# A change to a kernel

A Trainium2 kernel in Tile. Each change is traced through the code before it is run; then its result is given, and at the end why.

## The inputs

From the reference program:

~~~python
D_MODEL = 1024
BATCH = 1
SEQ = 1024
DEPTH = 2
GRID_W = 64
CTX_LEN = 256
N_MIXERS = 2
N_ATTN_LAYERS = (DEPTH + N_MIXERS - 1) // N_MIXERS
N_LRU_LAYERS = DEPTH // N_MIXERS
HEAD_DIM = 64
N_HEADS = D_MODEL // HEAD_DIM
N_KV_HEADS = 4
GQA_GROUP = N_HEADS // N_KV_HEADS
WINDOW = 128
BLOCK = 128
ROPE_BASE = 10000.0
D_RNN = 1280
LRU_BLOCK_W = 256
N_LRU_BLOCKS = D_RNN // LRU_BLOCK_W
CONV_W = 4
CONV_LEFT = 2
LRU_C = 8.0
D_FF = 4 * D_MODEL
N_MOD = 6
EPS = 1e-6
NEG_INF = -1e30
kernel_name = 'hybrid_swa_rglru_diffusion_block'
_drawn_inputs = setup_inputs
def setup_inputs(seed: int = 0) -> dict:
    key = jax.random.key(seed)
    ks = jax.random.split(key, 24)
    f32 = jnp.float32
    nrm = lambda k, shape, s: jax.random.normal(k, shape, f32) * s
    nqkv = (N_HEADS + 2 * N_KV_HEADS) * HEAD_DIM
    u = jax.random.uniform(ks[20], (N_LRU_LAYERS, 2, D_RNN), f32, 0.9, 0.999)
    s = u ** (1.0 / LRU_C)
    lam = jnp.log(s) - jnp.log1p(-s)
    return {
        'x': nrm(ks[0], (BATCH, SEQ, D_MODEL), 1.0),
        'c': nrm(ks[1], (BATCH, D_MODEL), 1.0),
        'ctx': nrm(ks[2], (BATCH, CTX_LEN, D_MODEL), 1.0),
        'c_ctx': nrm(ks[3], (D_MODEL,), 1.0),
        'ada_w': nrm(ks[4], (DEPTH, D_MODEL, N_MOD * D_MODEL), 0.5 * D_MODEL ** -0.5),
        'ada_b': nrm(ks[5], (DEPTH, N_MOD * D_MODEL), 0.01),
        'norm_g': 1.0 + nrm(ks[6], (DEPTH, 4, D_MODEL), 0.05),
        'mlp_w1': nrm(ks[7], (DEPTH, D_MODEL, D_FF), D_MODEL ** -0.5),
        'mlp_w2': nrm(ks[8], (DEPTH, D_FF, D_MODEL), D_FF ** -0.5),
        'attn_w_qkv': nrm(ks[9], (N_ATTN_LAYERS, D_MODEL, nqkv), D_MODEL ** -0.5),
        'attn_w_o': nrm(ks[10], (N_ATTN_LAYERS, N_HEADS * HEAD_DIM, D_MODEL), (N_HEADS * HEAD_DIM) ** -0.5),
        'attn_sink': nrm(ks[11], (N_ATTN_LAYERS, N_HEADS), 0.5),
        'lru_w_in': nrm(ks[12], (N_LRU_LAYERS, D_MODEL, 2 * D_RNN), D_MODEL ** -0.5),
        'lru_conv_w': nrm(ks[13], (N_LRU_LAYERS, CONV_W, D_RNN), CONV_W ** -0.5),
        'lru_conv_b': nrm(ks[14], (N_LRU_LAYERS, D_RNN), 0.01),
        'lru_w_a': nrm(ks[15], (N_LRU_LAYERS, 2, N_LRU_BLOCKS, LRU_BLOCK_W, LRU_BLOCK_W), LRU_BLOCK_W ** -0.5),
        'lru_b_a': nrm(ks[16], (N_LRU_LAYERS, 2, D_RNN), 0.01),
        'lru_w_i': nrm(ks[17], (N_LRU_LAYERS, 2, N_LRU_BLOCKS, LRU_BLOCK_W, LRU_BLOCK_W), LRU_BLOCK_W ** -0.5),
        'lru_b_i': nrm(ks[18], (N_LRU_LAYERS, 2, D_RNN), 0.01),
        'lru_lam': lam,
        'lru_w_out': nrm(ks[19], (N_LRU_LAYERS, D_RNN, D_MODEL), D_RNN ** -0.5),
    }
def setup_inputs(seed=0):
    import zlib
    import numpy as np
    out = dict(_drawn_inputs(seed))
    spreads = {}
    factors = {'attn_sink': 8.0, 'lru_conv_b': 8.0, 'lru_w_a': 3.07, 'lru_b_a': 200.0, 'lru_b_i': 64.0}
    for name, (base, spread) in spreads.items():
        noise = np.random.default_rng([zlib.crc32(name.encode()), seed]).standard_normal(out[name].shape)
        drawn = base * np.exp(spread * noise) if base else spread * noise
        out[name] = __import__('jax').numpy.asarray(drawn.astype(out[name].dtype))
    for name, factor in factors.items():
        out[name] = (out[name] * factor).astype(out[name].dtype)
    return out
~~~

## The kernel

This version passes the check below. Parts that the changes do not touch are left out, as marked.

~~~python
import math
from contextlib import ExitStack
import numpy as np
import concourse.bass as bass
from concourse import mybir
F32 = mybir.dt.float32
F32R = mybir.dt.float32r
BF16 = mybir.dt.bfloat16
AF = mybir.ActivationFunctionType
ALU = mybir.AluOpType
AX = mybir.AxisListType
PSUM = bass.MemoryType.PSUM
DRAM = bass.MemoryType.DRAM
P = 128
D = 1024
KT = 8
NX = 8
NC = 2
NT = NX + NC
NFF = 32
NR = 10
NB = 5
EPS = 1e-6
NEG = -1e30
# ... lines 25 to 32 stand in the diff
        self.filler = iter(())
        self.nid = 0
    def name(self, s):
        self.nid += 1
        return f"{s}_{self.nid}"
    def fill(self, n=1):
        for _ in range(n):
            next(self.filler, None)
    def drain(self):
        for _ in self.filler:
            pass
    def raw(self, src, pool=None, tag="raw"):
        t = (pool or self.rawp).tile([P, 1024], F32, tag=tag, name=self.name("raw"))
        self.nc.sync.dma_start(out=t, in_=src)
        return t
    def wunit(self, src, pool=None, tag="w", hi="act"):
        nc = self.nc
        t = self.raw(src)
        hl = (pool or self.wp).tile([P, 2, 1024], F32R, tag=tag, name=self.name("w"))
        if hi == "act":
            nc.scalar.copy(out=hl[:, 0], in_=t)
        else:
            nc.vector.tensor_copy(hl[:, 0], t)
        nc.vector.tensor_tensor(out=hl[:, 1], in0=t, in1=hl[:, 0].bitcast(F32), op=ALU.subtract)
        return hl
    def mm3(self, o, lh, ll, rh, rl, start, stop):
        mm = self.nc.tensor.matmul
        mm(o, lhsT=lh, rhs=rh, start=start, stop=False)
        mm(o, lhsT=lh, rhs=rl, start=False, stop=False)
        mm(o, lhsT=ll, rhs=rh, start=False, stop=stop)
    def sumsq(self, x):
        ss = self.sm.tile([P, 1], F32, tag="ss", name=self.name("ss"))
        self.nc.scalar.activation(out=self.junk, in_=x, func=AF.Square, accum_out=ss)
        return ss
    def rstd(self, ss):
        nc = self.nc
        r = self.sm.tile([P, 1], F32, tag="rs", name=self.name("rs"))
# ... lines 70 to 76 stand in the diff
        st = 1 if g == 2 else 0
# ... lines 78 to 84 stand in the diff
        f = self.hf.tile([P, 512], F32, tag="hf", name=self.name("hf"))
        nc.vector.tensor_scalar(out=f[:, :T], in0=ph[:, :T], scalar1=gs, scalar2=sh, op0=ALU.mult, op1=ALU.add)
        eng = nc.gpsimd if lo == "pool" else nc.vector
        eng.tensor_tensor(out=h[:, 1], in0=f[:, :T], in1=h[:, 0].bitcast(F32), op=ALU.subtract)
        return h
    def ada_chunk(self, l, s, streams):
        nc = self.nc
        accs = [None, None]
        for k in range(KT):
            t = self.raw(self.A["ada_w"][l, k * P:(k + 1) * P, s * D:(s + 1) * D])
            for st in range(streams):
                if k == 0:
                    accs[st] = self.accp.tile([P, D], F32, tag="t4", name=self.name("acc"))
# ... lines 98 to 103 left out
        for st in range(streams):
# ... lines 105 to 107 left out
        pv = pa[:, 0:16].rearrange("p (f s) -> p f s", s=2)[:, :, 0:streams]
# ... lines 109 to 125 left out
    def gate_rows(self, l, s, streams):
        nc = self.nc
        for st in range(streams):
            pt = self.trp.tile([P, 512], F32, tag="tr", name=self.name("gt"))
# ... lines 130 to 133 left out
    def gate_tile(self, l, s, st, dst):
        row = self.g_d[l * 2 + (s == 5), st].rearrange("k p -> (k p)").unsqueeze(0)
        self.nc.sync.dma_start(out=dst, in_=row.broadcast_to([P, D]))
    def residual(self, y, G, x):
        nc = self.nc
        r = self.rstd(self.sumsq(y))
        nc.vector.scalar_tensor_tensor(out=y, in0=y, scalar=r, in1=G, op0=ALU.mult, op1=ALU.mult)
        nc.gpsimd.tensor_tensor(out=x[:, 0:384], in0=x[:, 0:384], in1=y[:, 0:384], op=ALU.add)
        nc.vector.tensor_tensor(out=x[:, 384:D], in0=x[:, 384:D], in1=y[:, 384:D], op=ALU.add)
    def residuals(self, ts, proj, ys, G, xs, put, norm):
# ... lines 144 to 170 stand in the diff
            self.nc.gpsimd.tensor_scalar(out=dst, in0=x, scalar1=r, scalar2=1.0, op0=ALU.mult, op1=ALU.mult)
        else:
            self.nc.vector.tensor_scalar(out=dst, in0=x, scalar1=r, scalar2=None, op0=ALU.mult)
    def hview(self, h, k, t, hl):
        g = 0 if t < 4 else (1 if t < 8 else 2)
        o = (t - GROUPS[g][0]) * P
        return h[k, g][:, hl, o:o + P]
    def run(self):
        tc, nc, A = self.tc, self.nc, self.A
        with ExitStack() as es:
# ... lines 181 to 184 left out
            self.rawp = en(tc.tile_pool(name="rawp", bufs=3))
            self.wp = en(tc.tile_pool(name="wp", bufs=4))
            self.trp = en(tc.tile_pool(name="trp", bufs=2, space=PSUM))
# ... lines 188 to 223 left out
            nc.vector.tensor_tensor(out=self.s2, in0=self.s2, in1=cc, op=ALU.mult)
            nc.vector.tensor_scalar(out=self.nsink, in0=self.sink, scalar1=-1.0, scalar2=None, op0=ALU.mult)
            self.attention_layer()
            self.lru_decay(v["lam"])
            if self.stop == "attn":
                return
# ... lines 230 to 262 stand in the diff
        a, b, z2, z = t
        nc.vector.tensor_scalar(out=a, in0=lam, scalar1=-1.0, scalar2=None, op0=ALU.mult)
        nc.vector.tensor_tensor(out=b, in0=a, in1=lam, op=ALU.max)
        nc.scalar.activation(out=z, in_=b, func=AF.Exp, scale=-1.0)
        nc.vector.tensor_scalar(out=b, in0=z, scalar1=2.0, scalar2=None, op0=ALU.add)
# ... lines 268 to 277 left out
        nc.vector.tensor_scalar(out=self.cn, in0=a, scalar1=-8.0, scalar2=None, op0=ALU.mult)
    def attention_layer(self):
        tc, nc, A = self.tc, self.nc, self.A
        with ExitStack() as e1:
            kvp = None
            with ExitStack() as e:
# ... lines 284 to 293 stand in the diff
                self.mm = en(tc.tile_pool(name="mm1", bufs=5, space=PSUM))
                self.pap = en(tc.tile_pool(name="pap", bufs=1, space=PSUM))
                rope = tab.tile([P, 2, NX, 64], F32, name="rope")
                xn = {}
                h = {}
                W = []
                with tc.tile_pool(name="xnp", bufs=10, side="right") as xnp, tc.tile_pool(name="raw0", bufs=4) as raw0:
                    def load_x(t):
                        xn[t] = xnp.tile([P, D], F32, tag="xn", name=f"xn{t}")
# ... lines 303 to 331 left out
                kvp = e1.enter_context(tc.tile_pool(name="kvp", bufs=1, side="right", reuse_waits="tile"))
                qt = en(tc.tile_pool(name="qt1", bufs=2))
                self.kT = kvp.tile([P, 4, 1280], F32R, name="kT")
                self.V = kvp.tile([P, NT, 4, 2, 64], F32R, name="V")
# ... lines 336 to 340 left out
                def gen():
                    for s in (2, 3, 4):
                        yield from self.ada_chunk(0, s, 2)
# ... lines 344 to 348 left out
                        ps = self.mm.tile([P, 512], F32, tag="mm", name=self.name("pq"))
# ... lines 350 to 397 left out
    def kv_out(self, qt, rope, ps, t):
# ... lines 399 to 407 left out
        nc.scalar.copy(out=khl[:, :, 0], in_=k3)
        nc.vector.tensor_tensor(out=khl[:, :, 1], in0=k3, in1=khl[:, :, 0].bitcast(F32), op=ALU.subtract)
        v3 = ps[:, 256:512].rearrange("p (g d) -> p g d", d=64)
        nc.scalar.copy(out=self.V[:, t, :, 0], in_=v3)
# ... lines 412 to 414 left out
            nc.tensor.transpose(tr[:, g * P:(g + 1) * P], kf[:, 512 + g * P:512 + (g + 1) * P], self.ident)
        nc.scalar.copy(out=self.kT[:, :, t * P:(t + 1) * P], in_=tr.rearrange("p (g n) -> p g n", g=4))
    def attention(self, e):
        tc, nc, A = self.tc, self.nc, self.A
        en = e.enter_context
        pool = lambda name, bufs, **kw: en(tc.tile_pool(name=name, bufs=bufs, reuse_waits="tile", **kw))
        wox = pool("wox", 4, side="right")
        self.gp = pool("gp", 2)
        qp = pool("qp", 2)
        qab = pool("qab", 2)
        pp = pool("pp", 8)
        ptp = pool("ptp", 3)
        op = pool("op", 2)
        oTp = pool("oTp", 8)
        self.xt = pool("xt", 3)
        sp = pool("sp", 2, space=PSUM)
        self.pvp = pool("pvp", 1, space=PSUM)
        self.mm = pool("mmA", 1, space=PSUM)
        self.ap = (qp, qab, pp, ptp, op, oTp, sp)
        Wo = []
        G = {}
        units = []
        cu = [(b, g) for b in range(NX, NT) for g in range(4)]
# ... lines 438 to 469 stand in the diff
        lo, hi = max(b - 1, 0), min(b + 1, NX - 1)
        return lo, hi, [8, 9] + list(range(lo, hi + 1))
    def attn_front(self, b, g, out):
        nc = self.nc
        mm = nc.tensor.matmul
        qp, qab, pp, ptp, op, oTp, sp = self.ap
# ... lines 476 to 481 left out
        nc.scalar.copy(out=qq[:, 0], in_=tr)
        nc.vector.tensor_tensor(out=qq[:, 1], in0=tr, in1=qq[:, 0].bitcast(F32), op=ALU.subtract)
        yield
        lo, hi, keys = self.attn_keys(b)
# ... lines 486 to 489 left out
        Ps = []
        for j in range(4):
            hd = g * 4 + j
            S = sp.tile([P, 1024], F32, tag="S", name=self.name("S"))
# ... lines 494 to 506 left out
            Pt = pp.tile([P, 640], F32, tag="P", name=self.name("P"))
# ... lines 508 to 510 left out
            if j % 2 == 1:
# ... lines 512 to 514 left out
                nc.vector.tensor_tensor(out=es[:, pr], in0=es[:, pr], in1=l[:, pr], op=ALU.add)
                nc.vector.reciprocal(out=es[:, pr], in_=es[:, pr])
                for i in (j - 1, j):
                    nc.gpsimd.tensor_scalar(out=Ps[i][:, :n], in0=Ps[i][:, :n], scalar1=es[:, i:i + 1], scalar2=1.0,
                                            op0=ALU.mult, op1=ALU.mult)
# ... lines 520 to 581 stand in the diff
            yield from self.ada_chunk(0, 5, 2)
            for s in (0, 1):
                yield from self.ada_chunk(1, s, 2)
            for s in (2, 3, 4, 5):
# ... lines 586 to 605 stand in the diff
        ps = self.mm.tile([P, 512], F32, tag="mm", name=self.name("pf"))
        w = W.rearrange("p a (k m) -> p a k m", k=KT)
        for k in range(KT):
            self.mm3(ps[:, :T], w[:, 0, k], w[:, 1, k], h[k, g][:, 0], h[k, g][:, 1], k == 0, k == KT - 1)
        return self.sqrelu(ps, T)
    def sqrelu(self, ps, T):
        nc = self.nc
        r = self.rp.tile([P, 512], F32, tag="r", name=self.name("r"))
        hid = (self.hidp if T == 512 else self.hid2p).tile([P, 2, T], F32R, tag="hid", name=self.name("hid"))
        nc.scalar.activation(out=r[:, :T], in_=ps[:, :T], func=AF.Relu)
        nc.scalar.activation(out=hid[:, 0], in_=r[:, :T], func=AF.Square)
# ... lines 617 to 623 stand in the diff
            ps = self.mm.tile([P, 512], F32, tag="mm", name=self.name("py"))
            for i, (z, W) in enumerate(ks):
# ... lines 626 to 636 stand in the diff
        ys = {}
        W1 = lambda m: self.wunit(A["w1"][l, m])
        W2 = lambda m: self.wunit(A["w2"][l, m])
        nxt = [W1(m) for m in range(F)]
# ... lines 641 to 653 stand in the diff
                    self.outproj([(hid[j, g], w2[j]) for j in range(F)], t, ys[t], c == 0)
                self.fill()
        self.drain()
# ... lines 657 to 748 stand in the diff
                t = up.tile([P, T], F32, tag="u", name=self.name("u"))
# ... lines 750 to 756 stand in the diff
        def gates(n, d, uh):
            W = self.wunit(A["wg"][n, d], hi="dve").rearrange("p e (a k j) -> p e a k j", a=2, k=2)
            ri = []
            for jt in range(2):
                t = rip.tile([P, 2, T], F32, tag="ri", name=self.name("ri"))
                for a in range(2):
                    for o, c in ((D, 256), (0, 512), (512, 512)):
                        ps = self.mm.tile([P, 512], F32, tag="mm", name=self.name("pg"))
# ... lines 765 to 772 left out
        def chain(n, d, ri, u):
            at = []
            for jt in range(2):
                cn = self.cn[:, d * NR + 2 * n + jt:d * NR + 2 * n + jt + 1]
                a = ap.tile([P, T], F32, tag="a", name=self.name("a"))
                r = ri[jt][:, 0]
# ... lines 779 to 785 stand in the diff
            yd = []
            for jt in range(2):
                r, b, a = ri[jt][:, 0], ri[jt][:, 1], at[jt]
                nc.scalar.activation(out=r, in_=r, func=AF.Sqrt, scale=-1.0)
                nc.vector.tensor_tensor(out=b, in0=b, in1=r, op=ALU.mult)
                cx = cp.tile([P, 256], F32, tag="cx", name=self.name("cx"))
                y = ydp.tile([P, D], F32, tag="yd", name=self.name("yd"))
# ... lines 793 to 798 left out
        def finish(n, y0, y1):
            zs = []
            for jt in range(2):
                ge = self.yp.tile([P, D], F32, tag="y", name=self.name("ge"))
                nc.sync.dma_start(out=ge, in_=self.ge_d[2 * n + jt])
                nc.gpsimd.tensor_tensor(out=y0[jt], in0=y0[jt], in1=y1[jt], op=ALU.add)
                nc.vector.tensor_tensor(out=ge, in0=ge, in1=y0[jt], op=ALU.mult)
                z = zp.tile([P, 2, D], F32R, tag="z", name=self.name("z"))
                nc.vector.tensor_copy(z[:, 0], ge)
                nc.gpsimd.tensor_tensor(out=z[:, 1], in0=ge, in1=z[:, 0].bitcast(F32), op=ALU.subtract)
                if "z" in self.dbg:
# ... lines 810 to 848 stand in the diff
    A = {}
    A["x"] = f(i["x"].reshape(NX, P, D))
    A["ctx"] = f(i["ctx"].reshape(NC, P, D))
    cc = np.stack([i["c"].reshape(KT, P).T, i["c_ctx"].reshape(KT, P).T], axis=2).reshape(P, 16)
    conv = np.concatenate([i["lru_conv_w"][0].reshape(4, NR, P), i["lru_conv_b"][0].reshape(1, NR, P)])
# ... lines 854 to 879 left out
def kernel(**inputs):
# ... lines 881 to 885 left out
    A = {k: nc.dram_tensor(f"in_{k}", a.shape, F32, kind="ExternalInput").ap() for k, a in arrays.items()}
# ... lines 887 to 891 left out
~~~

## The check

Each version is built for the chip and then run in the instruction-level simulator with its race detector on. The run must end, and the outputs must be finite and agree with the reference within bounds. A version can fail by a data race, a semaphore race, a deadlock, NaN or inf, wrong values, a read of memory that it has not written, or a refusal by the build. The simulator fills memory that was never written with NaN and refuses most reads of bytes that still belong to an earlier tile. Tile gives a tile its slot at its first write; tiles of one tag take their slots in the order in which the code first writes them, while other ready work may be reordered; a deadlock over slots is found when the kernel is built. The race detector takes semaphore waits and drains, with what follows from them, as order. Queue order serves between TensorE's matmuls and transposes, except in the row-tile case below; on another engine it does not order a compute instruction's write after an earlier compute instruction's read, whatever the distance. It also counts as data races, when nothing orders them, two engines on one PSUM bank and 32-partition quadrant, reads included; two matmuls from different row tiles of one tiling mode into one bank and quadrant; and two Pool instructions in which different Q7 cores both read or both write the same 16 partitions, the cores being counted from each operand's start partition. A wait on an engine's compute instruction covers its earlier compute instructions. Most reads of SBUF or PSUM bytes last written under another tensor's name are refused, padding included.

## Change 1, to the kernel above

~~~diff
--- before.py
+++ after.py
@@ -25,8 +25,7 @@
 GROUPS = ((0, 4), (4, 4), (8, 2))
 SMALL = dict(cc=16, ada_b=96, norm_g=64, conv=50, gate_b=40, lam=20, sink=16)
 class Body:
-    WOLAG = 500
-    PATTERN = "bfbfbfbfbbq"
+    ZONE = dict(x=1.0, c=0.5, q=0.75, S=(0.05, 0.22, 0.4, 0.57), t0=0.0, dt=0.17, lag=1.6, w0=1.3, dw=1 / 6)
     def __init__(self, tc, A, out, dbg=None, stop=None):
         self.tc, self.nc, self.A, self.out = tc, tc.nc, A, out
         self.dbg, self.stop = dbg or {}, stop
@@ -70,7 +69,7 @@
         nc.vector.tensor_scalar(out=r, in0=ss, scalar1=1.0 / D, scalar2=EPS, op0=ALU.mult, op1=ALU.add)
         nc.gpsimd.tensor_tensor(out=r, in0=r, in1=self.mhalf, op=ALU.pow)
         return r
-    def hgen_k(self, k, g, xn, l, s, hp, lo="pool"):
+    def hgen_k(self, k, g, xn, l, s, hp=None, lo="pool"):
         nc = self.nc
         t0, n = GROUPS[g]
         T = n * P
@@ -78,7 +77,7 @@
         ph = self.trp.tile([P, 512], F32, tag="tr", name=self.name("ph"))
         for j in range(n):
             nc.tensor.transpose(ph[:, j * P:(j + 1) * P], xn[t0 + j][:, k * P:(k + 1) * P], self.ident)
-        h = hp.tile([P, 2, T], F32R, tag="h" if n == 4 else "h2", name=self.name("h"))
+        h = (hp or self.hp)[g].tile([P, 2, T], F32R, tag="h", name=self.name("h"))
         gs = self.mod[:, l, s + 1, k, st:st + 1]
         sh = self.mod[:, l, s, k, st:st + 1]
         nc.scalar.activation(out=h[:, 0], in_=ph[:, :T], func=AF.Identity, scale=gs, bias=sh)
@@ -144,27 +143,26 @@
         nc = self.nc
         ts = list(ts)
         E = mybir.EngineType
-        r, rn = {}, {}
+        sy, sx, r = {}, {}, {}
         with self.tc.manual_schedule(engines={E.Activation, E.DVE, E.Pool}):
-            for i in range(len(ts) + 3):
-                at = lambda d: ts[i - d] if 0 <= i - d < len(ts) else None
-                t = at(0)
-                if t is not None:
-                    proj(t)
-                    r[t] = self.rstd(self.sumsq(ys[t]))
-                t = at(1)
-                if t is not None:
-                    y, x = ys[t], xs[t]
-                    nc.vector.scalar_tensor_tensor(out=y, in0=y, scalar=r[t], in1=G, op0=ALU.mult, op1=ALU.mult)
+            for i in range(len(ts) + 2):
+                cur, prv, old = (ts[i - d] if 0 <= i - d < len(ts) else None for d in range(3))
+                if prv is not None:
+                    r[prv] = self.rstd(sy[prv])
+                if old is not None and norm:
+                    rn = self.rstd(sx[old])
+                    nc.gpsimd.tensor_scalar(out=ys[old], in0=xs[old], scalar1=rn, scalar2=1.0, op0=ALU.mult, op1=ALU.mult)
+                if cur is not None:
+                    proj(cur)
+                    sy[cur] = self.sumsq(ys[cur])
+                if prv is not None:
+                    y, x = ys[prv], xs[prv]
+                    nc.vector.scalar_tensor_tensor(out=y, in0=y, scalar=r[prv], in1=G, op0=ALU.mult, op1=ALU.mult)
                     nc.gpsimd.tensor_tensor(out=x[:, 0:384], in0=x[:, 0:384], in1=y[:, 0:384], op=ALU.add)
                     nc.vector.tensor_tensor(out=x[:, 384:D], in0=x[:, 384:D], in1=y[:, 384:D], op=ALU.add)
-                    put(t)
-                t = at(2)
-                if t is not None and norm:
-                    rn[t] = self.rstd(self.sumsq(xs[t]))
-                t = at(3)
-                if t is not None and norm:
-                    nc.gpsimd.tensor_scalar(out=ys[t], in0=xs[t], scalar1=rn[t], scalar2=1.0, op0=ALU.mult, op1=ALU.mult)
+                    put(prv)
+                    if norm:
+                        sx[prv] = self.sumsq(x)
     def normed(self, x, dst, eng="pool"):
         r = self.rstd(self.sumsq(x))
         if eng == "pool":
@@ -230,33 +228,30 @@
             self.yp = en(tc.tile_pool(name="yp", bufs=10, reuse_waits="tile"))
             self.mm = en(tc.tile_pool(name="mm2", bufs=6, space=PSUM, reuse_waits="tile"))
             with ExitStack() as e2:
-                self.mlp_pools(e2)
-                h = self.layer0_mlp()
+                self.mlp_pools(e2, 3)
+                h, late = self.layer0_mlp()
                 if self.stop == "mlp0":
                     return
-                self.lru_a(h)
+                self.lru_a(h, late)
             if self.stop == "lru_a":
                 return
-            with ExitStack() as e2:
-                ys = self.lru_b(e2)
-            if self.stop == "lru":
-                return
-            with ExitStack() as e2:
-                self.mlp_pools(e2)
-                h = {}
-                for g in range(2):
-                    for k in range(KT):
-                        h[k, g] = self.hgen_k(k, g, ys, 1, 3, self.hx(), lo="dve" if (k + g) % 2 else "pool")
-                self.mlp(1, h, 2)
-    def mlp_pools(self, e):
+            self.lru_b()
+    def mlp_pools(self, e, ng):
         pool = lambda name, bufs: e.enter_context(self.tc.tile_pool(name=self.name(name), bufs=bufs, reuse_waits="tile"))
-        self.hp = pool("hp", 16)
-        self.h2p = pool("h2p", 8)
+        def big():
+            self.hp = {0: pool("hpa", 8), 1: pool("hpb", 8)}
+            if ng == 3:
+                self.hp[2] = pool("hpc", 8)
+        if ng == 3:
+            big()
         self.hidp = pool("hidp", 4)
-        self.hid2p = pool("hid2p", 2)
+        if ng == 3:
+            self.hid2p = pool("hid2p", 2)
         self.t4 = self.accp = pool("t4", 2)
         self.hf = pool("hf", 2)
         self.rp = pool("rp", 2)
+        if ng < 3:
+            big()
     def lru_decay(self, lam):
         nc = self.nc
         t = [self.sm.tile([P, 20], F32, tag=f"ld{i}", name=f"ld{i}", bufs=1) for i in range(4)]
@@ -284,10 +279,7 @@
                 en = e.enter_context
                 hp = en(tc.tile_pool(name="hp1", bufs=16))
                 h2p = en(tc.tile_pool(name="h2p1", bufs=8))
-                class HP:
-                    def tile(self_, shape, dt, tag, name):
-                        return (hp if tag == "h" else h2p).tile(shape, dt, tag=tag, name=name)
-                self.hpx = HP()
+                self.hpx = {0: hp, 1: hp, 2: h2p}
                 tab = en(tc.tile_pool(name="tab", bufs=1))
                 self.accp = en(tc.tile_pool(name="accp1", bufs=2))
                 self.hf = en(tc.tile_pool(name="hf1", bufs=2))
@@ -438,32 +430,50 @@
         for b in range(NX):
             for g in range(4):
                 units.append((b, g))
-                if cu:
+                if cu and (4 * b + g) % 3 == 2:
                     units.append(cu.pop(0))
+        ev = []
+        T = 0.0
+        Z = self.ZONE
+        starts = []
+        fo = [[] for _ in units]
+        fronts = [self.attn_front(b, g, fo[i]) for i, (b, g) in enumerate(units)]
         oT = {}
-        fo = [[] for _ in units]
-        for _ in self.attn_front(*units[0], fo[0]):
-            pass
-        nxt = self.attn_front(*units[1], fo[1])
-        next(nxt)
+        woq = []
+        wt = 0.0
         for i, (b, g) in enumerate(units):
+            nk = len(self.attn_keys(b)[2])
+            dur = Z["x"] if b < NX else Z["c"]
+            starts.append((T, dur))
+            T += dur
+        for i, (b, g) in enumerate(units):
+            t0, d = starts[i]
+            tq, dq = starts[i - 2] if i > 1 else (-3.0 + i, 1.0)
+            ts, ds = starts[i - 1] if i else (-1.0, 1.0)
+            ev.append((tq + Z["q"] * dq, 1, lambda f=fronts[i]: next(f)))
+            for j in range(4):
+                ev.append((ts + Z["S"][j] * ds, 2, lambda f=fronts[i]: next(f)))
+            tp, pv = self.attn_back(b, g, fo[i], oT)
+            n = len(self.attn_keys(b)[2])
+            for j in range(n):
+                ev.append((t0 + d * (Z["t0"] + j * Z["dt"] * 5 / n), 0, lambda f=tp, j=j: f(j)))
+                ev.append((t0 + d * (Z["t0"] + (j * 5 / n + Z["lag"]) * Z["dt"]), 3, lambda f=pv, j=j: f(j)))
             if b == 0:
                 for j in (2 * g, 2 * g + 1):
-                    Wo.append(self.wunit(A["wo"][j], pool=wox if j >= 4 else None, tag="wox" if j >= 4 else "w", hi="dve"))
-            front, bo = nxt, []
-            back = self.attn_back(b, g, fo[i], bo)
-            nxt = self.attn_front(*units[i + 2], fo[i + 2]) if i + 2 < len(units) else None
-            for c in self.PATTERN:
-                gen = {"b": back, "f": front, "q": nxt}[c]
-                if gen is not None:
-                    next(gen, None)
-            for _ in back:
-                pass
-            oT[b, g] = bo[0]
+                    ev.append((t0, -1, lambda j=j: Wo.append(
+                        self.wunit(A["wo"][j], pool=wox if j >= 4 else None, tag="wox" if j >= 4 else "w", hi="dve"))))
             if g == 3:
-                with self.tc.high_priority(-self.WOLAG):
-                    for w in self.wo(b, [oT[b, j] for j in range(4)], Wo, G):
-                        w()
+                w = self.wo(b, oT, Wo, G)
+                wt = max(wt, t0 + d * Z["w0"])
+                for n in range(24):
+                    ev.append((wt, 4, lambda f=w: next(f, None)))
+                    wt += Z["dw"]
+        ev.sort(key=lambda e: e[0])
+        self.run_events(ev)
+    def run_events(self, ev):
+        with self.tc.manual_schedule(engines={mybir.EngineType.PE}):
+            for e in ev:
+                e[2]()
     def attn_keys(self, b):
         if b >= NX:
             return 0, -1, [8, 9]
@@ -520,62 +530,69 @@
             if j == 3:
                 out += [Ps, keys]
             yield
-    def attn_back(self, b, g, front, out):
+    def attn_back(self, b, g, front, oTs):
         nc = self.nc
         mm = nc.tensor.matmul
         qp, qab, pp, ptp, op, oTp, sp = self.ap
-        Ps, keys = front
-        acc = self.pvp.tile([P, 512], F32, tag="pv", name=self.name("pv"))
-        for i, kt in enumerate(keys):
+        box = {}
+        def tp(i):
+            Ps, keys = front
             tr = self.trp.tile([P, 512], F32, tag="tr", name=self.name("tp"))
             for j in range(4):
                 nc.tensor.transpose(tr[:, j * P:(j + 1) * P], Ps[j][:, i * P:(i + 1) * P], self.ident)
             pt = ptp.tile([P, 2, 512], F32R, tag="pt", name=self.name("pt"))
             nc.scalar.copy(out=pt[:, 0], in_=tr)
             nc.vector.tensor_tensor(out=pt[:, 1], in0=tr, in1=pt[:, 0].bitcast(F32), op=ALU.subtract)
-            v = self.V[:, kt, g].rearrange("p e d -> p (e d)")
-            mm(acc, lhsT=v, rhs=pt[:, 0], start=i == 0, stop=False)
-            mm(acc, lhsT=v, rhs=pt[:, 1], start=False, stop=i == len(keys) - 1)
+            box[i] = pt
+        def pv(i):
+            Ps, keys = front
+            if i == 0:
+                box["acc"] = self.pvp.tile([P, 512], F32, tag="pv", name=self.name("pv"))
+            acc = box["acc"]
+            v = self.V[:, keys[i], g].rearrange("p e d -> p (e d)")
+            mm(acc, lhsT=v, rhs=box[i][:, 0], start=i == 0, stop=False)
+            mm(acc, lhsT=v, rhs=box[i][:, 1], start=False, stop=i == len(keys) - 1)
             if i < len(keys) - 1:
+                return
+            a4 = acc.rearrange("p (j t) -> p j t", j=4)
+            oo = op.tile([P, 2, 2, P], F32, tag="oo", name=self.name("oo"))
+            nc.scalar.copy(out=oo[0:64, 0], in_=a4[64:128, 0::2])
+            nc.scalar.copy(out=oo[64:128, 0], in_=a4[0:64, 1::2])
+            nc.vector.tensor_tensor(out=oo[0:64, 1], in0=a4[0:64, 0::2], in1=oo[0:64, 0], op=ALU.add)
+            nc.vector.tensor_tensor(out=oo[64:128, 1], in0=a4[64:128, 1::2], in1=oo[64:128, 0], op=ALU.add)
+            oT = oTp.tile([P, 2, 2, P], F32R, tag="oT", name=self.name("oT"))
+            nc.scalar.copy(out=oT[:, 0], in_=oo[:, 1])
+            nc.gpsimd.tensor_tensor(out=oT[:, 1], in0=oo[:, 1], in1=oT[:, 0].bitcast(F32), op=ALU.subtract)
+            oTs[b, g] = oT
+        return tp, pv
+    def wo(self, b, oTs, Wo, G):
+        nc, A = self.nc, self.A
+        if b // NX not in G:
+            G[b // NX] = self.gp.tile([P, D], F32, tag="G", name=self.name("G"))
+            self.gate_tile(0, 2, b // NX, G[b // NX])
+        y = self.xt.tile([P, D], F32, tag="xt", name=self.name("y"))
+        for n in range(2):
+            ps = self.mm.tile([P, 512], F32, tag="mm", name=self.name("py"))
+            ns = slice(n * 512, (n + 1) * 512)
+            i = 0
+            for k in range(KT):
+                o = oTs[b, k // 2]
+                for x, w in ((0, 0), (0, 1), (1, 0)):
+                    nc.tensor.matmul(ps, lhsT=o[:, x, k % 2], rhs=Wo[k][:, w, ns], start=i == 0, stop=i == 3 * KT - 1)
+                    i += 1
+                    if i % 2 == 0 and i < 3 * KT:
+                        yield
+            nc.scalar.copy(out=y[:, ns], in_=ps)
+            if n == 0:
                 yield
-        a4 = acc.rearrange("p (j t) -> p j t", j=4)
-        oo = op.tile([P, 2, 2, P], F32, tag="oo", name=self.name("oo"))
-        nc.scalar.copy(out=oo[0:64, 0], in_=a4[64:128, 0::2])
-        nc.scalar.copy(out=oo[64:128, 0], in_=a4[0:64, 1::2])
-        nc.vector.tensor_tensor(out=oo[0:64, 1], in0=a4[0:64, 0::2], in1=oo[0:64, 0], op=ALU.add)
-        nc.vector.tensor_tensor(out=oo[64:128, 1], in0=a4[64:128, 1::2], in1=oo[64:128, 0], op=ALU.add)
-        oT = oTp.tile([P, 2, 2, P], F32R, tag="oT", name=self.name("oT"))
-        nc.scalar.copy(out=oT[:, 0], in_=oo[:, 1])
-        nc.gpsimd.tensor_tensor(out=oT[:, 1], in0=oo[:, 1], in1=oT[:, 0].bitcast(F32), op=ALU.subtract)
-        out.append(oT)
-        yield
-    def wo(self, b, oT, Wo, G):
-        nc, A = self.nc, self.A
-        box = {}
-        def half(n):
-            if n == 0 and b // NX not in G:
-                G[b // NX] = self.gp.tile([P, D], F32, tag="G", name=self.name("G"))
-                self.gate_tile(0, 2, b // NX, G[b // NX])
-            if n == 0:
-                box["y"] = self.xt.tile([P, D], F32, tag="xt", name=self.name("y"))
-            y = box["y"]
-            ps = self.mm.tile([P, 512], F32, tag="mm", name=self.name("py"))
-            for i in range(KT):
-                o = oT[i // 2]
-                self.mm3(ps, o[:, 0, i % 2], o[:, 1, i % 2], Wo[i][:, 0, n * 512:(n + 1) * 512], Wo[i][:, 1, n * 512:(n + 1) * 512],
-                         i == 0, i == KT - 1)
-            nc.scalar.copy(out=y[:, n * 512:(n + 1) * 512], in_=ps)
-            if n == 0:
-                return
-            x = self.xt.tile([P, D], F32, tag="xt", name=self.name("x"))
-            nc.sync.dma_start(out=x, in_=A["x"][b] if b < NX else A["ctx"][b - NX])
-            self.residual(y, G[b // NX], x)
-            nc.sync.dma_start(out=self.x_d[0, b], in_=x)
-            if "x1" in self.dbg:
-                nc.sync.dma_start(out=self.dbg["x1"][b], in_=x)
-            self.normed(x, y)
-            nc.sync.dma_start(out=self.xn_d[b], in_=y)
-        return [lambda: half(0), lambda: half(1)]
+        x = self.xt.tile([P, D], F32, tag="xt", name=self.name("x"))
+        nc.sync.dma_start(out=x, in_=A["x"][b] if b < NX else A["ctx"][b - NX])
+        self.residual(y, G[b // NX], x)
+        nc.sync.dma_start(out=self.x_d[0, b], in_=x)
+        if "x1" in self.dbg:
+            nc.sync.dma_start(out=self.dbg["x1"][b], in_=x)
+        self.normed(x, y)
+        nc.sync.dma_start(out=self.xn_d[b], in_=y)
     def layer0_mlp(self):
         nc, A = self.nc, self.A
         def gen():
@@ -586,20 +603,16 @@
                 yield from self.ada_chunk(1, s, 1)
         self.filler = gen()
         xn = {}
-        for t in range(NT):
-            xn[t] = self.yp.tile([P, D], F32, tag="y", name=self.name("xn"))
-            nc.sync.dma_start(out=xn[t], in_=self.xn_d[t])
         h = {}
-        for g in range(3):
+        def make(g):
+            for t in range(GROUPS[g][0], sum(GROUPS[g])):
+                xn[t] = self.yp.tile([P, D], F32, tag="y", name=self.name("xn"))
+                nc.sync.dma_start(out=xn[t], in_=self.xn_d[t])
             for k in range(KT):
-                h[k, g] = self.hgen_k(k, g, xn, 0, 3, self.hx(), lo="dve" if (k + g) % 2 else "pool")
-        return self.mlp(0, h, 3)
-    def hx(self):
-        hp, h2p = self.hp, self.h2p
-        class HP:
-            def tile(self_, shape, dt, tag, name):
-                return (hp if tag == "h" else h2p).tile(shape, dt, tag=tag, name=name)
-        return HP()
+                h[k, g] = self.hgen_k(k, g, xn, 0, 3, lo="dve" if (k + g) % 2 else "pool")
+        make(2)
+        make(0)
+        return self.mlp(0, h, (2, 0, 1), lambda: make(1))
     def mlp1(self, l, W, h, g):
         nc = self.nc
         T = GROUPS[g][1] * P
@@ -617,7 +630,7 @@
         nc.gpsimd.tensor_tensor(out=r[:, :T], in0=r[:, :T], in1=r[:, :T], op=ALU.mult)
         nc.gpsimd.tensor_tensor(out=hid[:, 1], in0=r[:, :T], in1=hid[:, 0].bitcast(F32), op=ALU.subtract)
         return hid
-    def outproj(self, ks, t, y, first):
+    def outproj(self, ks, t, y, first, eng="act"):
         nc = self.nc
         o = (t % 4) * P
         for n in range(2):
@@ -626,11 +639,13 @@
                 self.mm3(ps, z[:, 0, o:o + P], z[:, 1, o:o + P], W[:, 0, n * 512:(n + 1) * 512], W[:, 1, n * 512:(n + 1) * 512],
                          i == 0, i == len(ks) - 1)
             ys = y[:, n * 512:(n + 1) * 512]
-            if first:
+            if first and eng == "act":
                 nc.scalar.copy(out=ys, in_=ps)
+            elif first:
+                nc.vector.tensor_copy(ys, ps)
             else:
                 nc.vector.tensor_tensor(out=ys, in0=ys, in1=ps, op=ALU.add)
-    def mlp(self, l, h, ng):
+    def mlp(self, l, h, order, late):
         nc, A = self.nc, self.A
         F = 2
         NCH = NFF // F
@@ -641,13 +656,20 @@
         for c in range(NCH - 1):
             w1 = nxt
             hid = {}
-            for j in range(F):
-                for g in range(ng):
-                    hid[j, g] = self.mlp1(l, w1[j], h, g)
-                    self.fill()
+            if c == 0:
+                for g in order:
+                    if g == order[-1]:
+                        late()
+                    for j in range(F):
+                        hid[j, g] = self.mlp1(l, w1[j], h, g)
+            else:
+                for j in range(F):
+                    for g in sorted(order):
+                        hid[j, g] = self.mlp1(l, w1[j], h, g)
+                        self.fill()
             w2 = [W2(c * F + j) for j in range(F)]
             nxt = [W1((c + 1) * F + j) for j in range(F)]
-            for g in range(ng):
+            for g in order if c == 0 else sorted(order):
                 for t in range(GROUPS[g][0], sum(GROUPS[g])):
                     if c == 0:
                         ys[t] = self.yp.tile([P, D], F32, tag="y", name=self.name("y"))
@@ -657,92 +679,115 @@
         c = NCH - 1
         w1 = nxt
         w2 = [W2(c * F + j) for j in range(F)]
-        order = (2, 0, 1) if ng == 3 else (0, 1)
         G = {}
         hn = {}
-        prev = None
         xn = {}
-        for g in order + (None,):
-            hid = None
-            if g is not None:
-                hid = [self.mlp1(l, w1[j], h, g) for j in range(F)]
-            if prev is not None:
-                pg, ph = prev
-                st = 1 if pg == 2 else 0
-                if st not in G:
-                    G[st] = self.gtile()
-                    self.gate_tile(l, 5, st, G[st])
-                xs = {}
-                def proj(t):
-                    self.outproj([(ph[j], w2[j]) for j in range(F)], t, ys[t], False)
-                    xs[t] = self.hp.tile([P, D], F32, tag="h", name=self.name("x"))
-                    nc.sync.dma_start(out=xs[t], in_=self.x_d[l * 2, t])
-                def put(t):
-                    if l == 0:
-                        if t < NX:
-                            nc.sync.dma_start(out=self.x_d[1, t], in_=xs[t])
-                        if "x2" in self.dbg:
-                            nc.sync.dma_start(out=self.dbg["x2"][t], in_=xs[t])
-                    else:
-                        nc.sync.dma_start(out=self.out[t], in_=xs[t])
-                    xn[t] = ys[t]
-                self.residuals(range(GROUPS[pg][0], sum(GROUPS[pg])), proj, ys, G[st], xs, put, l == 0)
-                if l == 0:
-                    for k in range(KT):
-                        hn[k, pg] = self.hgen_k(k, pg, xn, 1, 0, self.hx(), lo="dve" if k % 2 else "pool")
-            prev = (g, hid)
-        return hn
+        xs = {}
+        hid = {}
+        def front(g):
+            hid[g] = [self.mlp1(l, w1[j], h, g) for j in range(F)]
+            for t in range(GROUPS[g][0], sum(GROUPS[g])):
+                xs[t] = self.hp[g % 2].tile([P, D], F32, tag="h", name=self.name("x"))
+                nc.sync.dma_start(out=xs[t], in_=self.x_d[l * 2, t])
+        def gen(g):
+            for k in range(KT):
+                hn[k, g] = self.hgen_k(k, g, xn, 1, 0, lo="dve" if k % 2 else "pool")
+        def proj(t):
+            self.outproj([(hid[g][j], w2[j]) for j in range(F)], t, ys[t], False)
+        def put(t):
+            if l == 0:
+                if t < NX:
+                    nc.sync.dma_start(out=self.x_d[1, t], in_=xs[t])
+                if "x2" in self.dbg:
+                    nc.sync.dma_start(out=self.dbg["x2"][t], in_=xs[t])
+            else:
+                nc.sync.dma_start(out=self.out[t], in_=xs[t])
+            xn[t] = ys[t]
+        for st in ((1, 0) if len(order) == 3 else (0,)):
+            G[st] = self.gtile()
+            self.gate_tile(l, 5, st, G[st])
+        front(order[0])
+        for i, g in enumerate(order):
+            if i + 1 < len(order):
+                front(order[i + 1])
+            self.residuals(range(GROUPS[g][0], sum(GROUPS[g])), proj, ys, G[1 if g == 2 else 0], xs, put, l == 0)
+            if l == 0 and i + 1 < len(order):
+                gen(g)
+        return hn, lambda: gen(order[-1])
     def gtile(self):
         return self.t4.tile([P, D], F32, tag="t4", name=self.name("G"))
-    def lru_a(self, h):
+    def lru_a(self, h, late):
         nc, A = self.nc, self.A
         order = []
         for m in range(NR):
             order += [NR + m, m]
-        for mi in order:
-            W = self.wunit(A["w_in"][mi])
-            w = W.rearrange("p a (k m) -> p a k m", k=KT)
-            rec = mi >= NR
-            m = mi % NR
-            dst = self.yp.tile([P, D], F32, tag="y", name=self.name("pre"))
-            if rec:
-                cx = self.hid2p.tile([P, 2, 256], F32, tag="hid", name=self.name("prec"))
-            for g in ((2, 0, 1) if rec else (0, 1)):
-                T = GROUPS[g][1] * P
-                ps = self.mm.tile([P, 512], F32, tag="mm", name=self.name("pi"))
-                for k in range(KT):
-                    self.mm3(ps[:, :T], w[:, 0, k], w[:, 1, k], h[k, g][:, 0], h[k, g][:, 1], k == 0, k == KT - 1)
-                d_ = dst[:, g * 512:(g + 1) * 512] if g < 2 else cx[:, 0]
-                nc.scalar.activation(out=d_, in_=ps[:, :T], func=AF.Identity if rec else AF.Gelu_apprx_tanh)
-            if rec:
-                u = self.yp.tile([P, D], F32, tag="y", name=self.name("u"))
-                cv = lambda i: self.conv[:, m, i:i + 1]
-                for p_, u_, o_ in ((dst, u, 0), (cx[:, 0], cx[:, 1], D)):
-                    nc.vector.tensor_scalar(out=u_, in0=p_, scalar1=cv(2), scalar2=cv(4), op0=ALU.mult, op1=ALU.add)
-                    for tap, a, b_ in ((0, u_[:, 2:], p_[:, :-2]), (1, u_[:, 1:], p_[:, :-1]), (3, u_[:, :-1], p_[:, 1:])):
-                        nc.vector.scalar_tensor_tensor(out=a, in0=b_, scalar=cv(tap), in1=a, op0=ALU.mult, op1=ALU.add)
-                    n = u_.shape[-1]
-                    nc.sync.dma_start(out=self.u_d[m, :, o_:o_ + n], in_=u_)
-                    if "u" in self.dbg:
-                        nc.sync.dma_start(out=self.dbg["u"][m, :, o_:o_ + n], in_=u_)
-            else:
+        class Unit:
+            pass
+        def start(mi):
+            v = Unit()
+            v.w = self.wunit(A["w_in"][mi]).rearrange("p a (k m) -> p a k m", k=KT)
+            v.rec, v.m = mi >= NR, mi % NR
+            v.dst = self.yp.tile([P, D], F32, tag="y", name=self.name("pre"))
+            if v.rec:
+                v.cx = self.hid2p.tile([P, 2, 256], F32, tag="hid", name=self.name("prec"))
+            return v
+        def part(v, g):
+            T = GROUPS[g][1] * P
+            ps = self.mm.tile([P, 512], F32, tag="mm", name=self.name("pi"))
+            for k in range(KT):
+                self.mm3(ps[:, :T], v.w[:, 0, k], v.w[:, 1, k], h[k, g][:, 0], h[k, g][:, 1], k == 0, k == KT - 1)
+            d_ = v.dst[:, g * 512:(g + 1) * 512] if g < 2 else v.cx[:, 0]
+            nc.scalar.activation(out=d_, in_=ps[:, :T], func=AF.Identity if v.rec else AF.Gelu_apprx_tanh)
+        def finish(v):
+            m, dst = v.m, v.dst
+            if not v.rec:
                 nc.sync.dma_start(out=self.ge_d[m], in_=dst)
                 if "ge" in self.dbg:
                     nc.sync.dma_start(out=self.dbg["ge"][m], in_=dst)
-    def lru_b(self, e):
+                return
+            u = self.yp.tile([P, D], F32, tag="y", name=self.name("u"))
+            cv = lambda i: self.conv[:, m, i:i + 1]
+            for p_, u_, o_ in ((dst, u, 0), (v.cx[:, 0], v.cx[:, 1], D)):
+                nc.vector.tensor_scalar(out=u_, in0=p_, scalar1=cv(2), scalar2=cv(4), op0=ALU.mult, op1=ALU.add)
+                for tap, a, b_ in ((0, u_[:, 2:], p_[:, :-2]), (1, u_[:, 1:], p_[:, :-1]), (3, u_[:, :-1], p_[:, 1:])):
+                    nc.vector.scalar_tensor_tensor(out=a, in0=b_, scalar=cv(tap), in1=a, op0=ALU.mult, op1=ALU.add)
+                n = u_.shape[-1]
+                nc.sync.dma_start(out=self.u_d[m, :, o_:o_ + n], in_=u_)
+                if "u" in self.dbg:
+                    nc.sync.dma_start(out=self.dbg["u"][m, :, o_:o_ + n], in_=u_)
+        LEAD = 4
+        vs = []
+        for mi in order[:LEAD]:
+            v = start(mi)
+            vs.append(v)
+            if v.rec:
+                part(v, 2)
+            part(v, 0)
+        late()
+        for i, v in enumerate(vs):
+            part(v, 1)
+            finish(v)
+        for mi in order[LEAD:]:
+            v = start(mi)
+            for g in (2, 0, 1) if v.rec else (0, 1):
+                part(v, g)
+            finish(v)
+    def lru_b(self):
+        with ExitStack() as e0, ExitStack() as e:
+            self.lru_blocks(e0, e)
+    def lru_blocks(self, e0, e):
         nc, A = self.nc, self.A
+        zp = e0.enter_context(self.tc.tile_pool(name="zp", bufs=2, reuse_waits="tile"))
         pool = lambda name, bufs: e.enter_context(self.tc.tile_pool(name=name, bufs=bufs, reuse_waits="tile"))
-        up = pool("up", 2)
-        uhp = pool("uhp", 2)
-        rip = pool("rip", 3)
         ap = pool("ap", 2)
         wt = pool("wt", 1)
         cp = pool("cp", 2)
         ydp = pool("ydp", 4)
-        zp = pool("zp", 2)
+        rip = pool("rip", 3)
+        uhp = pool("uhp", 2)
+        up = pool("up", 3)
         T = 1280
         ys = {}
-        G = {}
         def load(n):
             u, uh = [], []
             for kt in range(2):
@@ -750,7 +795,7 @@
                 nc.sync.dma_start(out=t, in_=self.u_d[2 * n + kt])
                 hl = uhp.tile([P, 2, T], F32R, tag="uh", name=self.name("uh"))
                 nc.vector.tensor_copy(hl[:, 0], t)
-                nc.gpsimd.tensor_tensor(out=hl[:, 1], in0=t, in1=hl[:, 0].bitcast(F32), op=ALU.subtract)
+                nc.vector.tensor_tensor(out=hl[:, 1], in0=t, in1=hl[:, 0].bitcast(F32), op=ALU.subtract)
                 u.append(t)
                 uh.append(hl)
             return u, uh
@@ -779,7 +824,10 @@
                 nc.scalar.activation(out=a, in_=r, func=AF.Exp, scale=cn)
                 nc.scalar.activation(out=r, in_=r, func=AF.Tanh, scale=cn)
                 w = wt.tile([P, T], F32, tag="w", name=self.name("wt"))
-                nc.gpsimd.tensor_tensor(out=w, in0=a, in1=a, op=ALU.mult)
+                if n in (0, NB - 1):
+                    nc.vector.tensor_tensor(out=w, in0=a, in1=a, op=ALU.mult)
+                else:
+                    nc.scalar.activation(out=w, in_=a, func=AF.Square)
                 nc.vector.scalar_tensor_tensor(out=r, in0=w, scalar=1.0, in1=r, op0=ALU.add, op1=ALU.mult)
                 nc.gpsimd.tensor_tensor(out=ri[jt][:, 1], in0=ri[jt][:, 1], in1=u[jt], op=ALU.mult)
                 at.append(a)
@@ -810,39 +858,54 @@
                     nc.sync.dma_start(out=self.dbg["z"][2 * n + jt], in_=ge)
                 zs.append(z)
             return zs
-        def wout(n, zs):
-            Wo = [self.wunit(A["w_out"][2 * n + kt], hi="dve") for kt in range(2)]
-            last = n == NB - 1
-            if last:
-                G[0] = ydp.tile([P, D], F32, tag="yd", name="G_lru")
-                self.gate_tile(1, 2, 0, G[0])
-            for t in range(NX):
+        def wout(n, zs, Wo, ts):
+            for t in ts:
                 if n == 0:
                     ys[t] = self.yp.tile([P, D], F32, tag="y", name=self.name("y"))
-                self.outproj([(z[:, :, (t // 4) * 512:(t // 4 + 1) * 512], w) for z, w in zip(zs, Wo)], t, ys[t], n == 0)
-                if last:
-                    if t % 2:
-                        x = rip.tile([P, 2, T], F32, tag="ri", name=self.name("x"))[:, 0, 0:D]
-                    else:
-                        x = ydp.tile([P, D], F32, tag="yd", name=self.name("x"))
-                    nc.sync.dma_start(out=x, in_=self.x_d[1, t])
-                    self.residual(ys[t], G[0], x)
-                    nc.sync.dma_start(out=self.x_d[2, t], in_=x)
-                    if "x3" in self.dbg:
-                        nc.sync.dma_start(out=self.dbg["x3"][t], in_=x)
-                    self.normed(x, ys[t])
-        pend = None
-        for n in range(NB):
-            u, uh = load(n)
-            ri = gates(n, 0, uh)
-            y0 = chain(n, 0, ri, u)
-            ri = gates(n, 1, uh)
-            if pend is not None:
-                wout(*pend)
-            y1 = chain(n, 1, ri, u)
-            pend = (n, finish(n, y0, y1))
-        wout(*pend)
-        return ys
+                self.outproj([(z[:, :, (t // 4) * 512:(t // 4 + 1) * 512], w) for z, w in zip(zs, Wo)], t, ys[t], n == 0, "dve")
+        def weights(n):
+            return [self.wunit(A["w_out"][2 * n + kt], hi="dve") for kt in range(2)]
+        with self.tc.manual_schedule(engines={mybir.EngineType.Activation}):
+            pend = Wo = None
+            u, uh = load(0)
+            for n in range(NB):
+                ri = gates(n, 0, uh)
+                if n:
+                    Wo = weights(n - 1)
+                y0 = chain(n, 0, ri, u)
+                cut = 3 if n == NB - 1 else NX // 2
+                if n:
+                    wout(n - 1, pend, Wo, range(cut))
+                ri = gates(n, 1, uh)
+                if n:
+                    wout(n - 1, pend, Wo, range(cut, NX))
+                y1 = chain(n, 1, ri, u)
+                if n < NB - 1:
+                    u, uh = load(n + 1)
+                pend = finish(n, y0, y1)
+        e.close()
+        self.mlp_pools(e, 2)
+        Wo = weights(NB - 1)
+        G = self.gtile()
+        self.gate_tile(1, 2, 0, G)
+        xs = {}
+        h = {}
+        for t in range(NX):
+            xs[t] = self.hp[1].tile([P, D], F32, tag="h", name=self.name("x"))
+            nc.sync.dma_start(out=xs[t], in_=self.x_d[1, t])
+        def put(t):
+            nc.sync.dma_start(out=self.x_d[2, t], in_=xs[t])
+            if "x3" in self.dbg:
+                nc.sync.dma_start(out=self.dbg["x3"][t], in_=xs[t])
+        def make(g):
+            for k in range(KT):
+                h[k, g] = self.hgen_k(k, g, ys, 1, 3, lo="dve" if (k + g) % 2 else "pool")
+        tail = lambda g: self.residuals(range(4 * g, 4 * g + 4), lambda t: wout(NB - 1, pend, Wo, [t]), ys, G, xs, put, True)
+        tail(0)
+        make(0)
+        tail(1)
+        if self.stop != "lru":
+            self.mlp(1, h, (0, 1), lambda: make(1))
 def prep(i):
     f = lambda a: np.ascontiguousarray(a)
     fm = lambda a: np.moveaxis(np.asarray(a).reshape(a.shape[:-1] + (-1, P)), -1, 0).reshape(P, -1)
~~~

### Trace

1. The diff, in order.
 - `WOLAG`/`PATTERN` become `ZONE`, a table of times.
 - `hgen_k`: the h tile comes from pool `[g]`, tag "h".
 - `residuals`: three stages, with `sumsq` and `rstd` moved.
 - `run`, `mlp_pools`: pools hpa, hpb, hpc with 8 slots each; `lru_b` now runs the last MLP.
 - `attention_layer`: `hpx` becomes a dict.
 - `attention`: ctx units follow x units with `(4 * b + g) % 3 == 2`; all work becomes timed events, sorted and emitted inside `manual_schedule` for PE.
 - `attn_back` splits into `tp` and `pv` (tags pt, pv, oo, oT); `wo` becomes a generator (tags mm, xt).
 - `layer0_mlp`, `mlp`, `lru_a`: a late group 1.
 - `lru_blocks`: pools reordered, up 3 slots, ACT scheduled manually, the tail on hpb.

2. Are the front generators far enough along when `tp` unpacks `Ps, keys = front`? A front yields once after the q part and once per j, and `out += [Ps, keys]` precedes the fifth yield. Events give 1 + 4 `next` calls. Unit 1: q at -2+0.75 = -1.25, S at 0.05 to 0.57, first tp at 1.0. Unit 0: -2.25, then -0.95 to -0.43, tp at 0. The list is filled in time.

3. P tiles: pp has 8 slots, 4 per unit. Unit i writes during unit i-1, when unit i-2 has made its last tp (0.68 into its own unit at n=5). pt: 3 slots; tp0, tp1 (0.17), pv0 (0.272), tp2 (0.34), pv1 (0.442). At most two are live at a new tp, so three suffice.

4. `wo` count: 24 matmuls per half. Yields come at i = 2, 4, ..., 22 (11), plus one after the first half. That is 23 yields; 24 `next` calls run it to the end. Event e of the first half emits matmuls 2e+1 and 2e+2; events 12 to 23 are the second half. Each oT is read in both halves, so oT j is free only after event 14+3j, at wt + (14+3j)/6.

5. Unit starts. x costs 1.0, ctx 0.5. ctx units follow x2, x5, x8, ..., x23 (eight pops). So x_m starts at m + 0.5·min(8, m//3), and c_k at 3.5k + 3. Numbering all 40 units from u0: x16 = u21 at 18.5, x19 = u25 at 22, x20 = u26 at 23, c6 = u27 at 24, x21 = u28 at 24.5, x22 = u29 at 25.5, x23 = u30 at 26.5, c7 = u31 at 27.5.

6. `wt` by hand, each `wo` taking 24/6 = 4.0:
 - x3: 3.5+1.3 = 4.8 to 8.8.
 - x7: 9.3 to 13.3.
 - x11: 13.8 to 17.8.
 - c3: max(17.8, 14.15) = 17.8 to 21.8.
 - x15: max(21.8, 18.8) = 21.8 to 25.8.
 - x19: max(25.8, 23.3) = 25.8 to 29.8.

 The first ctx `wo` leaves a backlog that nothing later absorbs.

7. Does oT, with `oTp = pool("oTp", 8)`, stand this backlog? oT of u_n needs n-7 earlier oT tiles freed. The free times come in fours, one group per `wo`: wo1 7.13 to 8.63, wo2 11.63 to 13.13, wo3 16.13 to 17.63, wo4 20.13 to 21.63, wo5 24.13 to 25.63, wo6 28.13 to 29.63. A late oT alone does not stop PE: `op` has 2 slots for oo and `pvp` has 1 for acc. If oT of u_n waits, oo of u_n and u_{n+1} stay live, acc of u_{n+2} cannot be evacuated, and pv(0) of u_{n+3} cannot begin. So the freeing matmul must be emitted before pv(0) of u_{n+3}.

8. The tight trips. u16 needs free 9 at 16.13; pv(0) of u19 is at 17.136: passes. u20 needs free 13 at 20.13; pv(0) of u23 is at 20.636: passes. u24 needs free 17 at 21.8+14/6 = 24.133; pv(0) of u27 (ctx) is at 24 + 0.5·1.6·0.17 = 24.136: passes by 0.003.

9. u28 needs free 21, the first of wo6: 25.8 + 2.333 = 28.133. pv(0) of u31 (c7) is at 27.5 + 0.136 = 27.636, which is earlier. Cross-check by listing live tiles: once wo5 has ended, oT of x16 to x19, c4, c5, c6 and x20 are live, exactly 8. x21's oT is the ninth, and its first reusable slot is x16's, read last by event 14 of wo6.

10. Follow the chain. `nc.scalar.copy(out=oT[:, 0], in_=oo[:, 1])` of u28 waits for a slot. oo of u28 is still to be read, and oo of u29 got the other slot when u27's oT was written (free 20, 25.63). u30's pvs run at 26.77 to 27.45, but its `nc.scalar.copy(out=oo[0:64, 0], ...)` has no oo slot, so its acc stays unread. u31's `mm(acc, lhsT=v, rhs=box[i][:, 0], start=i == 0, ...)` needs the sole pv slot. PE stands there.

11. Could PE go past to wo6's event 14? `run_events` emits the sorted events under `manual_schedule(engines={mybir.EngineType.PE})`, which pins PE to emission order, and the Trainium skill states that matmuls start and complete in program order. The matmul that frees x16's oT is behind the waiting pv. Could ACT escape by writing a later oT first? Tiles of one tag are first written in code order, and no slot is free anyway. The cycle is closed: pv(u31) → acc → oo(u30) → oo(u28) → oT(u28) → wo6 matmul → pv(u31).

12. Remaining places. `mlp`'s last chunk: xs for group 2 goes into hpa while h[k,0] fills it; those slots free after `mlp1` of group 0, which does not need xs, so no cycle there. Layer 0 yp: 2+4+4 xn tiles fill 10 slots before ys is first written, and the xn tiles are released by transposes emitted earlier. `lru_blocks`: z stays in `zp` on `e0`, so `e.close()` leaves it standing. `lru_blocks` moves the low-part subtract and w to DVE or ACT on SBUF operands, which is legal. The SBUF total cannot be formed from the printed lines.

13. Forecast: a slot cycle fixed by the emission order and by printed pool sizes, independent of timing on the chip. It is met while building the attention layer, before any value is computed. The one leaning point is that `manual_schedule` holds PE strictly to the order of the events. Deadlock is expected.

Verdict before the run: it deadlocks (chance of passing: 14 in 100).

### Result

The version deadlocked.

~~~text
DeadlockException: Deadlock detected!
Tile w_1393_7509 (needed by I-7510, InstTensorCopy from kernel.py::52) is waiting for a slot of tag 'w' of pool 'wp' (bufs=4); all of that tag's slots are held by w_314_2044, w_316_2049, w_341_2166, w_343_2171.
Tile raw_1444_7796 (needed by I-7797, InstDMACopy from kernel.py::45) is waiting for a slot of tag 'raw' of pool 'rawp' (bufs=3); all of that tag's slots are held by raw_1392_7507, raw_1394_7512, raw_1442_7791.
Tile oT_1038_5687 (needed by I-5688, InstTensorCopy from kernel.py::564) is waiting for a slot of tag 'oT' of pool 'oTp' (bufs=8); all of that tag's slots are held by oT_1010_5539, oT_805_4491, oT_866_4800, oT_892_4924, oT_908_5016, oT_943_5185, oT_968_5323, oT_994_5447.
Tile q_1166_6346 (needed by I-6347, InstDMACopy from kernel.py::487) is waiting for a slot of tag 'q' of pool 'qp' (bufs=2); all of that tag's slots are held by q_1113_6065, q_1136_6189.
Tile oo_1094_5963 (needed by I-5964, InstTensorCopy from kernel.py::559) is waiting for a slot of tag 'oo' of pool 'op' (bufs=2); all of that tag's slots are held by oo_1037_5682, oo_1069_5841.
Tile pv_1103_6013 (needed by I-6014, InstMatmult from kernel.py::553) is waiting for a slot of tag 'pv' of pool 'pvp' (bufs=1); all of that tag's slots are held by pv_1080_5890.
If the tiles on a line above must be live at the same time, raise bufs= for their tag or give some of them another tag.
  line 951, in kernel: with _tile.TileContext(nc) as tc:
~~~

## Trying a fix

Steps 8 to 11 found this: oT_1038 is x21's, oo_1037 and oo_1069 hold `op`, and pv_1103 is c7's. Releases 21 and 25 (32.13 against 31.27) both come late. Sooner `wo` releases cure both; `dw` = 1/8 supplies them without SBUF.

~~~diff
--- before.py
+++ after.py
@@ -26,5 +26,5 @@
 SMALL = dict(cc=16, ada_b=96, norm_g=64, conv=50, gate_b=40, lam=20, sink=16)
 class Body:
-    ZONE = dict(x=1.0, c=0.5, q=0.75, S=(0.05, 0.22, 0.4, 0.57), t0=0.0, dt=0.17, lag=1.6, w0=1.3, dw=1 / 6)
+    ZONE = dict(x=1.0, c=0.5, q=0.75, S=(0.05, 0.22, 0.4, 0.57), t0=0.0, dt=0.17, lag=1.6, w0=1.3, dw=1 / 8)
     def __init__(self, tc, A, out, dbg=None, stop=None):
         self.tc, self.nc, self.A, self.out = tc, tc.nc, A, out
~~~

Each `wo` now spans 3.0. Release 21 falls at 25.05 before 27.636, release 25 at 29.55 before 31.272; the narrowest trip is release 9, 15.55 before 17.136. Starts stay behind each block's last pv, so no operand is missing. No space is added. What remains is what the deadlock hid: a slot cycle or a race in the reworked MLP and LRU parts. The schedule itself looks sound, so passing is favoured. Chance of passing: 72 in 100.

The patched version passed the check.

The run confirms that pacing alone removes the cycle and that nothing it hid fails the check; the patched version was not run on a chip. The patch cures the fault: the freeing matmuls are really emitted earlier. It gives up some spreading, packing each `wo` into 3.0 units instead of 4.0. A ninth `oTp` slot would also fit the times, by 0.139 at releases 21 and 25, for 2 KiB per partition, not run.

## Why change 1 failed

The rule is that a tile gets its slot at its first write, with one tag's tiles in code order, so an engine held to emission order must be given the freeing matmul before any matmul that the full pool stalls. The slot part is the checker's; the order rests on the code. Before the change, `attention` had the same eight `oTp` slots, but each block's `wo` was emitted after its units at lowered priority and outside a manual schedule, so PE was likely free to take it while a `pv` waited.

On a chip. The build stops while the instructions are being ordered, so no program exists and nothing reaches a chip.

The trace in hindsight. The forecast was right, and by the reported cause. Steps 7 to 10 decided it; the name gaps of 16 before `oT_908` and `oT_1010` fit the short context units c5 and c6.

Step 6's "a backlog that nothing later absorbs" holds only in that the lag never clears: it is 3.65 at c3, 3.0 at x15, 2.5 at x19 and 2.0 at x23, and c7's `wo` then starts 5.65 late. The trace stops at the first late release; by the same arithmetic releases 22, 25, 26 and 29 are late as well. The times in steps 8 and 9 hold.

Step 11 rests on the unprinted meaning of `manual_schedule`, a doubt that step 13 admits. The deadlock fits that reading, and so does the pass of the patched version, which changed nothing but the times of the `wo` events. The waits on `w`, `raw` and `q` were not in the trace and likely followed from the stall, since none remained in the patched version.

To carry over. Where a change emits one engine's work from a sorted table of times, compute for each pool tag when the freeing instruction is emitted and compare it with the first instruction stalled by a full pool, including units interleaved out of block order and work pushed late by a running maximum.
